# A change to a kernel

A Trainium2 kernel in raw Bass for eight cores. Each change is traced through the code before it is run; then its result is given, and at the end why.

## The inputs

From the reference program:

~~~python
D_MODEL = 1024
BATCH = 8
SEQ = 4096
DEPTH = 2
MEM_LEN = 256
BLOCK = 128
DIFF_HEADS = 8
DIFF_DK = 64
DIFF_DV = 2 * DIFF_DK
SWA_HEADS = 8
SWA_KV_HEADS = 2
SWA_HD = 64
WINDOW = 128
MEM_HEADS = 4
MEM_HD = 128
N_BRANCH = 3
D_FF = 2816
NEG_INF = -1e30
EPS = 1e-6
DIFF_QK_W = DIFF_HEADS * 2 * DIFF_DK
DIFF_V_W = DIFF_HEADS * DIFF_DV
SWA_Q_W = SWA_HEADS * SWA_HD
SWA_KV_W = SWA_KV_HEADS * SWA_HD
MEM_Q_W = MEM_HEADS * MEM_HD
GATE_W = N_BRANCH * D_MODEL
IN_SIZES = [DIFF_QK_W, DIFF_QK_W, DIFF_V_W, SWA_Q_W, SWA_KV_W, SWA_KV_W, MEM_Q_W, GATE_W]
IN_SPLITS = [int(v) for v in np.cumsum(IN_SIZES)[:-1]]
IN_W = int(sum(IN_SIZES))
kernel_name = "hybrid_gated_diffattn_swa_mem_macaron"
def setup_inputs(seed: int = 0) -> dict:
    key = jax.random.key(seed)
    ks = jax.random.split(key, 24)
    L, D, F = DEPTH, D_MODEL, D_FF
    def w(k, shape, fan_in):
        return jax.random.normal(k, shape, jnp.float32) * (fan_in ** -0.5)
    def gain(k, shape):
        return 1.0 + 0.01 * jax.random.normal(k, shape, jnp.float32)
    return {
        "x": jax.random.normal(ks[0], (BATCH, SEQ, D), jnp.float32),
        "mem": jax.random.normal(ks[1], (BATCH, MEM_LEN, D), jnp.float32),
        "ffn1_norm": gain(ks[2], (L, D)),
        "ffn1_wi": w(ks[3], (L, D, 2 * F), D),
        "ffn1_wo": w(ks[4], (L, F, D), F),
        "mix_norm": gain(ks[5], (L, D)),
        "w_in": w(ks[6], (L, D, IN_W), D),
        "diff_lambda": 0.1 * jax.random.normal(ks[7], (L, 4, DIFF_DK), jnp.float32),
        "diff_subnorm": gain(ks[8], (L, DIFF_DV)),
        "swa_sinks": 0.5 * jax.random.normal(ks[9], (L, SWA_HEADS), jnp.float32),
        "mem_norm": gain(ks[10], (L, D)),
        "w_mem_kv": w(ks[11], (L, D, 2 * MEM_Q_W), D),
        "w_br_diff": w(ks[12], (L, DIFF_V_W, D), DIFF_V_W),
        "w_br_swa": w(ks[13], (L, SWA_Q_W, D), SWA_Q_W),
        "w_br_mem": w(ks[14], (L, MEM_Q_W, D), MEM_Q_W),
        "w_out": w(ks[15], (L, D, D), D),
        "ffn2_norm": gain(ks[16], (L, D)),
        "ffn2_wi": w(ks[17], (L, D, 2 * F), D),
        "ffn2_wo": w(ks[18], (L, F, D), F),
        "final_norm": gain(ks[19], (D,)),
    }
~~~

## The kernel

This version passes the check below. Parts that the changes do not touch are left out, as marked.

~~~python
import math
import numpy as np
from contextlib import ExitStack
import concourse.bass as bass
import concourse.mybir as mybir
from concourse.bass_utils import run_bass_kernel_spmd
F32 = mybir.dt.float32
BF16 = mybir.dt.bfloat16
ALU = mybir.AluOpType
AF = mybir.ActivationFunctionType
D = 1024
S = 4096
# ... lines 13 to 18 left out
T = 512
NT = S // T
KC = D // 128
NJ = DFF // 128
NJP = NJ // 2
NEG = -30000.0
# ... lines 25 to 32 stand in the diff
V1W = 66
ENGS = ("pe", "act", "dve", "pool", "sp")
NDSEM = {"sp": 88, "pool": 44}
class Res:
    __slots__ = ("name", "writers", "readers", "base", "dead")
    def __init__(self, name="", base=()):
        self.name = name
        self.writers = []
        self.readers = []
        self.base = list(base)
        self.dead = False
# ... lines 44 to 48 left out
        self.dma = dma
# ... lines 50 to 52 left out
class Rec:
    def __init__(self, nc, stack):
        self.nc = nc
        self.ops = {e: [] for e in ENGS}
        self.esem = {e: stack.enter_context(nc.semaphore("s_" + e)) for e in ENGS if e != "sp"}
        self.dsem = {e: [stack.enter_context(nc.semaphore("d_%s%d" % (e, i))) for i in range(n)]
# ... lines 59 to 64 left out
    def op(self, eng, fn, reads=(), writes=(), dma=False, over=()):
        o = Op(eng, fn, dma)
        deps = {}
        def add(d, strong):
            if d is o:
                return
            k = id(d)
            if k not in deps or (strong and not deps[k][1]):
                deps[k] = (d, strong)
# ... lines 74 to 112 left out
    def plan(self):
        seen = {e: {} for e in ENGS}
        esem = set(id(s) for s in self.esem.values())
        for o in self.seq:
# ... lines 117 to 124 left out
            for k, (sem, val, d) in want.items():
                if any(x is not d and x.snap.get(k, 0) >= val for _, _, x in want.values()):
                    continue
                o.waits.append((sem, val))
            for k, (sem, val, d) in want.items():
# ... lines 130 to 134 left out
            if o.dma or o.needed:
                o.snap = {k: v for k, v in have.items() if k in esem}
            o.deps = None
    def emit(self):
# ... lines 139 to 150 left out
        with nc.Block() as block:
            def run(ename):
                def body(eng):
                    for o in self.ops[ename]:
# ... lines 155 to 159 left out
                        if o.dma:
                            ins.then_inc(o.tok[0], 16)
                        elif o.needed:
                            ins.then_inc(o.tok[0], 1)
# ... lines 164 to 172 left out
        self.res = res
        self.lo = lo
# ... lines 175 to 181 left out
        self.mir = False
        self.on_free = []
    def span(self, off, size, mir=None):
        mir = self.mir if mir is None else mir
        lo = TOT - off - size if mir else off
# ... lines 187 to 190 left out
    def alloc(self, off, size, name, mir=None):
        lo, hi = self.span(off, size, mir)
        assert lo % 4 == 0 and size % 4 == 0
        base = []
        keep = []
        for e in self.live:
            if e[0] < hi and lo < e[1]:
                assert e[3], ("in use", name, e[2].name)
                r = e[2]
                r.dead = True
                base += [(x, False) for x in r.readers] + [(w, True) for w in r.writers]
                if not r.writers:
                    base += list(r.base)
                if e[0] < lo:
                    keep.append([e[0], lo, r, True])
                if hi < e[1]:
                    keep.append([hi, e[1], r, True])
            else:
                keep.append(e)
        res = Res(name, base)
        keep.append([lo, hi, res, False])
        self.live = keep
        ap = self.big[:, lo // 2:hi // 2]
        return Buf(res, lo, hi, ap, ap.bitcast(F32))
    def free(self, *bufs):
        for b in bufs:
            for e in self.live:
                if e[2] is b.res:
                    e[3] = True
        for f in self.on_free:
            f()
class Loader:
    def __init__(self, mem):
        self.mem = mem
        self.q = []
    def add(self, off, size, fn, mir=None, ready=None):
        lo, hi = self.mem.span(off, size, mir)
        self.q.append((lo, hi, fn, ready))
    def pump(self):
        while self.q:
            lo, hi, fn, ready = self.q[0]
            if not self.mem.is_free(lo, hi) or (ready is not None and not ready()):
                return
            self.q.pop(0)
            fn()
class Ctx:
    pass
def mm_group(ps, pairs, start=True, stop=True, skip=False):
    def fn(e):
        ins = None
        n = len(pairs)
        for i, (l, r) in enumerate(pairs):
            ins = e.matmul(ps, lhsT=l, rhs=r, start=(start and i == 0), stop=(stop and i == n - 1),
                           skip_group_check=skip)
        return ins
    return fn
def build():
    nc = bass.Bass("TRN2", target_bir_lowering=False)
    stack = ExitStack()
# ... lines 250 to 252 left out
def _build(nc, stack):
    rec = Rec(nc, stack)
    g = Ctx()
    g.nc, g.rec = nc, rec
    def din(name, shape, dt=F32):
        return nc.dram_tensor(name, list(shape), dt, kind="ExternalInput").ap()
    def scr(name, shape, dt):
        return nc.dram_tensor(name, list(shape), dt, kind="Internal").ap()
# ... lines 261 to 265 left out
    g.w_mem_kv = din("w_mem_kv", [DEPTH, D, D])
    g.w_br_diff = din("w_br_diff", [DEPTH, D, D])
    g.w_br_swa = din("w_br_swa", [DEPTH, 512, D])
    g.w_br_mem = din("w_br_mem", [DEPTH, 512, D])
    g.w_out = din("w_out", [DEPTH, D, D])
    g.gains_d = din("gains", [9, D])
# ... lines 272 to 277 stand in the diff
    g.out = nc.dram_tensor("out", [S, D], F32, kind="ExternalOutput").ap()
    g.R = scr("R", [S, D], F32)
# ... lines 280 to 282 left out
    g.OS = scr("OS", [S, 512], BF16)
    g.OM = scr("OM", [S, 512], BF16)
# ... lines 285 to 293 left out
    g.r_OS = [Res("OS") for t in range(NT)]
    g.r_OM = [Res("OM") for t in range(NT)]
    g.r_W16 = {}
    def sb(name, shape, dt):
        return stack.enter_context(nc.sbuf_tensor(name, list(shape), dt))
    g.BIG = sb("BIG", [128, TOT // 2], BF16)
    g.mem = Mem(g.BIG)
    g.wl = Loader(g.mem)
    g.al = Loader(g.mem)
    g.mem.on_free = [g.wl.pump, g.al.pump]
    g.PS = stack.enter_context(nc.psum_tensor("PS", [128, 4096], F32))
    g.psum = [g.PS[:, i * 512:(i + 1) * 512] for i in range(8)]
    g.psr = [Res("ps%d" % i) for i in range(8)]
    g.W = {}
    g.rc = Res("const")
    g.cb = sb("cb", [128, NC16], BF16)
    g.r_id = Res("ident")
# ... lines 311 to 316 stand in the diff
    rec.op("dve", lambda e: e.memset(g.nhalf, -0.5), writes=[g.r_nh])
    g.qpat = sb("qpat_sb", [128, T], BF16)
    g.grow = [sb("grow%d" % i, [128, D], F32) for i in range(2)]
    g.r_grow = [Res("grow0"), Res("grow1")]
# ... lines 321 to 344 left out
    rec = g.rec
# ... lines 346 to 362 left out
        mem = g.mem
# ... lines 364 to 377 left out
        g, rec = self.g, self.g.rec
# ... lines 379 to 389 left out
OFF_FFN = {"xnT": (0, 8192), "hid": 16384, "sa": (38912, 40960), "rt": (43008, 47104, 51200), "junk": 55296,
           "xr": (57344, 59392), "wo": 61440, "wi": 106496}
def prologue(g):
    rec, mem, sm = g.rec, g.mem, g.small
    mem.mir = False
# ... lines 395 to 446 left out
    def scalars():
# ... lines 448 to 459 left out
        for l in range(DEPTH):
# ... lines 461 to 468 left out
            for i in range(2):
                rec.op("dve", lambda e, i=i, b=b: e.reduce_sum(out=sm[:, b + i:b + i + 1],
                                                               in_=lt.f32[:, i * 64:(i + 1) * 64],
                                                               axis=mybir.AxisListType.X),
# ... lines 473 to 475 left out
            rec.op("dve", lambda e, b=b, li=li: e.scalar_tensor_tensor(out=sm[:, b + 2:b + 3], in0=sm[:, b + 1:b + 2],
                                                                       scalar=-li, in1=sm[:, b:b + 1], op0=ALU.add,
                                                                       op1=ALU.subtract),
                   reads=[g.r_sm], writes=[g.r_sm])
            rec.op("act", lambda e, l=l: e.activation(out=sm[:, 40 + 8 * l:48 + 8 * l],
                                                      in_=sm[:, 40 + 8 * l:48 + 8 * l], func=AF.Exp),
# ... lines 482 to 490 stand in the diff
        mem.free(*(m0 + km + [lp, lt]))
    request_ffn(g, 0, 0, False, {3: first_rows, 7: rest})
def load_T(g, buf, src, t, r_src, nw, c0=0, nc8=8, n=T):
    assert len(r_src.writers) == nw, (r_src.name, t, len(r_src.writers), nw)
    out = buf.ap[:, c0 * n:(c0 + nc8) * n].rearrange("p (c n) -> p c n", c=nc8)
    g.rec.op("sp", lambda e: e.dma_start(out=out, in_=src, transpose=True) if t is None else
             e.dma_start(out=out, in_=src[t * T:(t + 1) * T, :], transpose=True),
             reads=[r_src], writes=[buf.res], dma=True)
def request_ffn(g, l, which, mir, between={}):
    rec, mem = g.rec, g.mem
# ... lines 501 to 537 left out
    rec = g.rec
# ... lines 539 to 559 left out
    rec, mem = g.rec, g.mem
    key = (l, which)
    first = l == 0 and which == 0
    last = l == DEPTH - 1 and which == 1
    mir = (l, which) in ((0, 1), (1, 0))
    mem.mir = mir
# ... lines 566 to 571 left out
    sa = [mem.alloc(o, 2048, "sa") for o in OFF_FFN["sa"]]
# ... lines 573 to 659 left out
    rec = g.rec
# ... lines 661 to 668 left out
O_WKD = 135168
O_MK = 139264
# ... lines 671 to 677 stand in the diff
O_MEMT = 189632
O_WMEM = (151616, 181440)
def request_mix(g, l):
    rec, mem = g.rec, g.mem
    mir = l == 1
    wv = g.w_in[l].rearrange("(c p) n -> p c n", p=128)
    wm = g.w_mem_kv[l].rearrange("(c p) n -> p c n", p=128)
    g.uT = [None] * NT
# ... lines 686 to 696 left out
        for kv in range(2):
# ... lines 698 to 717 left out
        g.uT[t] = b
# ... lines 719 to 721 left out
    for t in range(1, NT):
        g.al.add(O_UT + 8192 * (7 - t), 8192, lambda t=t: ut(t), mir,
                 ready=(lambda: len(g.r_XN[NT - 1].writers) == 4 and g.rows is None) if t == 7 else None)
    def wd(h):
        b = mem.alloc(6144 * (7 - h), 6144, "wdiff", mir)
        g.W[("wd", l, h)] = b
        v = b.ap.rearrange("p (a c n) -> p a c n", a=3, c=KC)
        for a in range(3):
# ... lines 730 to 737 stand in the diff
    mem.mir = mir
    g.al.pump()
    g.wl.pump()
# ... lines 741 to 747 stand in the diff
    QZ = [None, None]
    QM = [None, None]
# ... lines 750 to 764 stand in the diff
        return 6 + npj[0] % 2
    def Wsm(c, col, n=128):
        o = c * SM_W + col - DIFF_W
        return wsm.ap[:, o:o + n]
    def proj(t):
# ... lines 770 to 773 left out
        def q(cs):
            pi = pjbank()
            ps = g.psum[pi]
# ... lines 777 to 779 left out
            rec.op("dve", lambda e: e.tensor_scalar(out=QZ[b].ap[0:64, o:o + T], in0=ps[0:64, :], scalar1=0.125,
                                                    scalar2=None, op0=ALU.mult), reads=[g.psr[pi]], writes=[QZ[b].res])
            rec.op("act", lambda e: e.mul(out=QZ[b].ap[64:128, o + T:o + 2 * T], in_=ps[64:128, :], mul=0.125),
                   reads=[g.psr[pi]], writes=[QZ[b].res])
        def k(kv):
            pi = pjbank()
# ... lines 786 to 794 stand in the diff
            ub = g.uT[t].ap
            def mm(e):
                ins = None
                for blk in range(4):
                    for c in range(KC):
                        o = c * T + blk * 128
                        ins = e.matmul(ps[:, blk * 128:(blk + 1) * 128], lhsT=ub[:, o:o + 128], rhs=Wsm(c, 3712),
                                       start=(c == 0), stop=(c == KC - 1))
                return ins
# ... lines 804 to 807 left out
        def m(hm):
            pi = pjbank()
            ps = g.psum[pi]
            rec.op("pe", mm_group(ps, [(Wsm(c, 3840 + hm * 128), U(c)) for c in range(KC)]),
                   reads=[wsm.res, g.uT[t].res], writes=[g.psr[pi]])
            rec.op("act", lambda e: e.copy(out=QM[b].ap[:, hm * T:(hm + 1) * T], in_=ps), reads=[g.psr[pi]],
                   writes=[QM[b].res])
        for kv in range(2):
            out.append(lambda kv=kv: k(kv))
        out.append(v)
        for cs in range(4):
            out.append(lambda cs=cs: q(cs))
# ... lines 820 to 827 stand in the diff
    memT = g.memT
    for hm in range(4):
        pi = pjbank()
        ps = g.psum[pi]
        rec.op("pe", mm_group(ps[:, 0:MEM], [(WM(c, hm * 128, 128), memT.ap[:, c * MEM:(c + 1) * MEM]) for c in range(KC)]),
# ... lines 833 to 835 left out
    for mc in range(2):
        pi = pjbank()
        ps = g.psum[pi]
        rec.op("pe", mm_group(ps, [(memT.ap[:, c * MEM + mc * 128:c * MEM + (mc + 1) * 128], WM(c, 512, 512))
                                   for c in range(KC)]),
               reads=[wm[0].res, wm[1].res, memT.res], writes=[g.psr[pi]])
        rec.op("dve", lambda e, mc=mc, ps=ps: e.tensor_copy(out=mv3[:, 4 * mc:4 * mc + 4, 0:128],
                                                            in_=ps.rearrange("p (b n) -> p b n", n=128)),
# ... lines 844 to 857 stand in the diff
    def emit_qk(it, i, t):
        b = t % 2
        sb_i = i % 2
        Sb = g.psum[sb_i]
        p = P[i % 4]
        if it[0] == "s":
            _, qb, cs = it
            kv = cs // 2
            n = 4 * t + qb
# ... lines 867 to 900 stand in the diff
                                        QM[b].ap[:, hm * T:(hm + 1) * T])]),
                   reads=[mk.res, QM[b].res], writes=[g.psr[sb_i]])
            rec.op("act", lambda e: e.activation(out=p.ap, in_=Sb, func=AF.Exp, scale=128.0 ** -0.5),
                   reads=[g.psr[sb_i]], writes=[p.res])
    nob = [0]
    def emit_pv(it, i, t):
        p = P[i % 4]
        if it[0] == "s":
            _, qb, cs = it
            kv = cs // 2
            n = 4 * t + qb
            ws = (1,) if n == 0 else (0, 1)
# ... lines 913 to 942 left out
        else:
# ... lines 944 to 946 left out
            for half in range(2):
                bk = 2 + (nob[0] - 1 + half) % 4
                def pvm(e, half=half, bk=bk):
                    ins = None
                    for q2 in range(2):
                        qb = half * 2 + q2
                        ins = e.matmul(g.psum[bk][:, q2 * OR:(q2 + 1) * OR], lhsT=p.ap[:, qb * 128:(qb + 1) * 128],
# ... lines 954 to 957 left out
                if mc == 1:
                    den, r_den = denm[nden[1] % 2]
                    nden[1] += 1
                    o3 = g.psum[bk][:, 0:2 * OR].rearrange("p (h n) -> p h n", n=OR)
                    rec.op("dve", lambda e, o3=o3, den=den: e.reciprocal(out=den, in_=o3[:, :, 128]), reads=[g.psr[bk]],
                           writes=[r_den])
                    ov = omb.ap.rearrange("p (q n) -> p q n", q=4)[:, half * 2:half * 2 + 2, hm * 128:(hm + 1) * 128]
                    rec.op("dve", lambda e, o3=o3, ov=ov, den=den: e.tensor_tensor(
# ... lines 966 to 984 stand in the diff
                                                  in_=osb.ap.rearrange("p (q n) -> p q n", q=4)),
               reads=[osb.res], writes=[g.r_OS[t]], dma=True)
# ... lines 987 to 993 stand in the diff
O_PD = 170240
O_OSB = 178432
# ... lines 996 to 1001 left out
def ka_init(g, l, kb):
    rec, mem = g.rec, g.mem
    out = []
    for m in range(2):
        b = mem.alloc(O_KA + 16384 * kb + 8192 * m, 8192, "KA")
        lo = 64 * (1 - m)
        rec.op("pool", lambda e, b=b, lo=lo: e.memset(b.ap[lo:lo + 64, :], 0.0), writes=[b.res])
        rec.op("pool", lambda e, b=b, lo=lo: e.dma_start(out=b.ap[lo:lo + 3, :], in_=g.kpat_d[:, :]), writes=[b.res],
               dma=True, over=[b.res])
        out.append(b)
# ... lines 1012 to 1017 stand in the diff
    mem.mir = mir
# ... lines 1019 to 1025 stand in the diff
        rec.op("pool", lambda e, v3=v3: e.memset(v3[:, :, 128:VS], 1.0), writes=[Vh[b].res])
    Vr = [[Res("Vh", [(w, True) for w in Vh[b].res.writers]) for t in range(NT)] for b in range(2)]
    NQ = 3
    QA = [[mem.alloc(O_QA + 2048 * b + 1024 * m, 1024, "QA") for m in range(2)] for b in range(NQ)]
    for b in range(NQ):
        for m in range(2):
            lo = 64 * (1 - m)
# ... lines 1033 to 1039 left out
    rec.op("sp", lambda e: e.dma_start(out=g.dgain[:], in_=g.dsub_d[l].partition_broadcast(128)),
           writes=[g.r_dgain], dma=True)
    rec.op("dve", lambda e: e.tensor_scalar(out=g.dgain[:], in0=g.dgain[:], scalar1=1.0 - li, scalar2=None, op0=ALU.mult),
# ... lines 1043 to 1048 stand in the diff
    def O(r):
        o = (4 + r // 3) * 512 + (r % 3) * OR
        return g.PS[:, o:o + OR]
    def wd(h, a, c):
        o = a * 1024 + c * 128
        return g.W[("wd", l, h)].ap[:, o:o + 128]
    def pieces(h, t, pis=(PJ, PJ, PJ)):
        kb = h % 2
        qb = (h * NT + t) % NQ
# ... lines 1058 to 1113 stand in the diff
        for qt in range(NT):
            for kb in range(4 * (qt + 1)):
# ... lines 1116 to 1131 stand in the diff
            f()
    pre = precast_ops(g, l, 1) + (precast_ops(g, l + 1, 0) if l + 1 < DEPTH else [])
# ... lines 1134 to 1137 left out
    def pv(h, qt, kb, pb):
        hb = h % 2
        j0 = max(kb - 4 * qt, 0)
        for bk in range(3):
# ... lines 1142 to 1144 left out
            def mm(e, rs_=rs_):
                ins = None
                for r in rs_:
                    j, m = r // 2, r % 2
                    ins = e.matmul(O(r), lhsT=Pd[pb].ap[:, m * T + j * 128:m * T + (j + 1) * 128],
                                   rhs=Vh[hb].ap[:, kb * VS:kb * VS + OR], start=(kb == 0 and r % 3 == 0),
                                   stop=(kb == 4 * qt + j), skip_group_check=True)
                return ins
# ... lines 1153 to 1164 left out
    def epilogue(h, qt):
# ... lines 1166 to 1205 left out
        pending.append((nst[0] + 4, e3))
        pending.append((nst[0] + 6, lambda: e4((0, 1))))
        pending.append((nst[0] + 7, lambda: e4((2, 3))))
    nst = [0]
    queue = []
    for i, (h, qt, kb) in enumerate(steps):
# ... lines 1212 to 1217 stand in the diff
        qb = (h * NT + qt) % NQ
        dl = kb - 4 * qt
        c0 = 128 * dl if dl > 0 else 0
        def qk(e):
            ins = None
            for m in range(2):
                Sb = Sslot[sl][:, m * T:(m + 1) * T]
                ins = e.matmul(Sb[:, c0:T], lhsT=KA[hb][m].ap[:, kb * 128:(kb + 1) * 128], rhs=QA[qb][m].ap[:, c0:T],
                               start=True, stop=(dl < 0), skip_group_check=True)
                if dl >= 0:
                    ins = e.matmul(Sb[:, c0:c0 + 128], lhsT=g.identb, rhs=g.tri, start=False, stop=True,
                                   skip_group_check=True)
            return ins
        rec.op("pe", mk_qk(KA, QA, Sslot, g, hb, sl, qb, kb, dl, c0),
               reads=[KAr[hb][kb // 4], QA[qb][0].res, QA[qb][1].res, g.rc], writes=r_S[sl])
        bias = 2.0 ** (-(h + 1)) * 128.0 * dl
        rec.op("act", lambda e, pb=pb, c0=c0, bias=bias, sl=sl: e.activation(
            out=Pd[pb].ap.rearrange("p (m n) -> p m n", m=2)[:, :, c0:T],
            in_=Sslot[sl].rearrange("p (m n) -> p m n", m=2)[:, :, c0:T], func=AF.Exp, bias=bias),
# ... lines 1237 to 1244 stand in the diff
        if len(queue) > LAG:
            pv(*queue.pop(0))
    while queue:
        nst[0] += 1
        pv(*queue.pop(0))
# ... lines 1250 to 1253 left out
    for kb in range(2):
# ... lines 1255 to 1263 left out
def mk_qk(KA, QA, Sslot, g, hb, sl, qb, kb, dl, c0):
    def qk(e):
        ins = None
        for m in range(2):
            Sb = Sslot[sl][:, m * T:(m + 1) * T]
            ins = e.matmul(Sb[:, c0:T], lhsT=KA[hb][m].ap[:, kb * 128:(kb + 1) * 128], rhs=QA[qb][m].ap[:, c0:T],
                           start=True, stop=(dl < 0), skip_group_check=True)
            if dl >= 0:
                ins = e.matmul(Sb[:, c0:c0 + 128], lhsT=g.identb, rhs=g.tri, start=False, stop=True,
# ... lines 1273 to 1283 stand in the diff
OFF_M2 = {"rt": (165888, 169984, 174080, 184320), "junk": 178176, "xr": (180224, 182272)}
def request_merge(g, l):
    rec, mem = g.rec, g.mem
    mir = l == 1
# ... lines 1288 to 1296 left out
    def br(oc):
        b = mem.alloc(O_BR[oc], 4096, "br", mir)
        g.W[("br", l, oc)] = b
        v = b.ap.rearrange("p (k n) -> p k n", n=128)
        for k0, nk, src in ((0, 8, g.w_br_diff), (8, 4, g.w_br_swa), (12, 4, g.w_br_mem)):
            sv = src[l].rearrange("(k p) n -> p k n", p=128)
            rec.op("pool", lambda e, k0=k0, nk=nk, sv=sv: e.dma_start(out=v[:, k0:k0 + nk, :],
                                                                      in_=sv[:, :, oc * 128:(oc + 1) * 128]),
                   writes=[b.res], dma=True)
    def wo():
        b = mem.alloc(O_M2WO, 16384, "m2wo", mir)
        g.W[("m2wo", l)] = b
        sv = g.w_out[l].rearrange("(k p) n -> p k n", p=128)
        for k0 in (0, 4):
            rec.op("pool", lambda e, k0=k0: e.dma_start(
                out=b.ap.rearrange("p (k n) -> p k n", k=8)[:, k0:k0 + 4, :], in_=sv[:, k0:k0 + 4, :]),
# ... lines 1313 to 1324 stand in the diff
        g.mu[0] = mem.alloc(O_U[0], 8192, "mu", mir)
        load_T(g, g.mu[0], g.XN, 0, g.r_XN[0], 4)
    def od0():
        g.mod[0] = mem.alloc(O_ODT[0], 8192, "mod", mir)
        load_T(g, g.mod[0], g.OD, 0, g.r_OD[0], 8 * (l + 1) if False else 8)
# ... lines 1330 to 1335 stand in the diff
    mem.mir = mir
    g.al.pump()
# ... lines 1338 to 1348 stand in the diff
    rows = Rows(g, OFF_M2, 4)
    mg = [mem.alloc(O_MG + 1024 * k, 1024, "mg") for k in range(8)]
# ... lines 1351 to 1358 left out
        for br in range(3):
# ... lines 1360 to 1371 left out
        for br, k0, nk, src, o in ((0, 0, 8, mod[b], 0), (1, 8, 4, mos[b], 0), (2, 12, 4, mos[b], 4)):
# ... lines 1373 to 1375 left out
        for br in range(3):
# ... lines 1377 to 1384 left out
    for t in range(NT):
        b = t % 2
        lastt = t == NT - 1
        if t + 1 < NT:
# ... lines 1389 to 1395 stand in the diff
            branches(t, oc, sgs)
            if lastt:
                mem.free(g.W[("br", l, oc)], g.W[("wg", l, oc)])
            if oc + 1 < KC:
                sgs = gates(t, oc + 1)
            elif t + 1 < NT:
# ... lines 1402 to 1407 stand in the diff
            mem.mir = mir
            load_T(g, g.xn[0], g.XN, 0, g.r_XN[0], 4)
# ... lines 1410 to 1429 left out
    mem.free(*([mu[1], mod[1], mos[1], wob] + mg + sg + mm_ + rows.bufs()))
    g.rows = None
def make_consts():
    c = np.zeros((128, NC16), np.float32)
    j = np.arange(128)[:, None].astype(np.float64)
# ... lines 1435 to 1451 stand in the diff
    shared = {
        "ffn1_wi": f(inp["ffn1_wi"]), "ffn2_wi": f(inp["ffn2_wi"]),
# ... lines 1454 to 1457 left out
        "gains": np.stack([n1[0], mx[0], n2[0], n1[1], mx[1], n2[1], f(inp["final_norm"]), mn[0], mn[1]]),
        "dsub": f(inp["diff_subnorm"]),
# ... lines 1460 to 1466 stand in the diff
        m["x"] = f(inp["x"][b])
        m["mem"] = f(inp["mem"][b])
        maps.append(m)
# ... lines 1470 to 1472 left out
    res = run_bass_kernel_spmd(nc, make_in_maps(inp), core_ids=list(range(NB)))
    return np.stack([np.asarray(r["out"]) for r in res.results], axis=0).astype(np.float32)
~~~

## The check

Each version is built for the chip and then run in the instruction-level simulator with its race detector on. The run must end, and the outputs must be finite and agree with the reference within bounds. A version can fail by a data race, a semaphore race, a deadlock, NaN or inf, wrong values, a read of memory that it has not written, or a refusal by the build. The simulator fills memory that was never written with NaN and refuses most reads of bytes that still belong to an earlier tile.

## Change 1, to the kernel above

~~~diff
--- before.py
+++ after.py
@@ -25,8 +25,9 @@
 DIFF_W = 3072
 WIN_A = 4352
 SM_W = WIN_A - DIFF_W
-C_IDENT, C_TRI, C_SWAMB = 0, 128, 256
-NC16 = 2304
+C_IDENT, C_TRI, C_SWM = 0, 128, 256
+NC16 = 768
+BIGP = 3.0e38
 TOT = 196608
 VS = 130
 OR = 129
@@ -272,6 +273,8 @@
     g.cf32_d = din("cf32", [128, NC16])
     g.qpat_d = din("qpat", [3, T])
     g.kpat_d = din("kpat", [3, S])
+    g.qs_d = din("qs", [2, 5, 8, T])
+    g.kss_d = din("kss", [2, 5, 2, T])
     g.dsub_d = din("dsub", [DEPTH, 128])
     g.dlam_d = din("diff_lambda", [DEPTH, 256])
     g.sinks_d = din("swa_sinks", [DEPTH, 8])
@@ -311,6 +314,7 @@
     rec.op("pool", lambda e: e.dma_start(out=g.cb[:, 0:128], in_=g.cf32_d[:, 0:128]), writes=[g.r_id], dma=True)
     g.identb = g.cb[:, C_IDENT:C_IDENT + 128]
     g.tri = g.cb[:, C_TRI:C_TRI + 128]
+    g.swm = g.cb[:, C_SWM:C_SWM + 512]
     g.small = sb("small", [128, 64], F32)
     g.nhalf = g.small[:, 60:64]
     g.r_nh = Res("nhalf")
@@ -482,9 +486,8 @@
                    reads=[g.r_sm], writes=[g.r_sm])
     def rest():
         scalars()
-        for f, w in ((128, 1024), (1152, NC16 - 1152)):
-            rec.op("pool", lambda e, f=f, w=w: e.dma_start(out=g.cb[:, f:f + w], in_=g.cf32_d[:, f:f + w]),
-                   reads=[g.r_id], writes=[g.rc], dma=True)
+        rec.op("pool", lambda e: e.dma_start(out=g.cb[:, 128:NC16], in_=g.cf32_d[:, 128:NC16]), reads=[g.r_id],
+               writes=[g.rc], dma=True)
         for lo in (0, 64):
             rec.op("pool", lambda e, lo=lo: e.dma_start(out=g.qpat[lo:lo + 3, :], in_=g.qpat_d[:, :]), writes=[g.rc],
                    dma=True)
@@ -671,7 +674,7 @@
 O_MV = 141312
 O_QZ = 143424
 O_QM = 159808
-O_KD = 168000
+O_KD = (168000, 0, 4096, 8192)
 O_V1 = 174144
 O_P = 177344
 O_OSM = 181440
@@ -730,8 +733,9 @@
             c0 = a * 1024 + h * 128
             rec.op("pool", lambda e, a=a, c0=c0: e.dma_start(out=v[:, a, :, :], in_=wv[:, :, c0:c0 + 128]),
                    writes=[b.res], dma=True)
+    g.swa_t = 0
     for h in range(8):
-        g.wl.add(6144 * (7 - h), 6144, lambda h=h: wd(h), mir)
+        g.wl.add(6144 * (7 - h), 6144, lambda h=h: wd(h), mir, ready=lambda h=h: g.swa_t >= min(h + 2, 6))
 def swa_mem(g, l):
     rec, mem, sm = g.rec, g.mem, g.small
     mir = l == 1
@@ -741,7 +745,14 @@
     wsm, wkd = g.W[("wsm", l)], g.W[("wkd", l)]
     esink = sm[:, 40 + 8 * l:48 + 8 * l]
     P = [mem.alloc(O_P + 1024 * i, 1024, "P") for i in range(4)]
-    KD = [mem.alloc(O_KD + 2048 * i, 2048, "KD") for i in range(3)]
+    KD = [[mem.alloc(o + 2048 * e, 2048, "KD") for e in range(2)] for o in O_KD]
+    def kd_init(i):
+        for hh in range(2):
+            b, lo = KD[i][hh], 64 * (1 - hh)
+            rec.op("dve", lambda e, b=b, lo=lo: e.memset(b.ap[lo:lo + 64, :], 0.0), writes=[b.res])
+            rec.op("pool", lambda e, b=b, lo=lo, i=i: e.dma_start(
+                out=b.ap[lo:lo + 5, :].rearrange("p (k n) -> p k n", k=2), in_=g.kss_d[i % 2]), writes=[b.res], dma=True,
+                over=[b.res])
     V1 = [mem.alloc(O_V1 + 1056 * i, 1056, "V1") for i in range(3)]
     mk = mem.alloc(O_MK, 2048, "mk")
     mv = mem.alloc(O_MV, 2080, "mv")
@@ -750,15 +761,25 @@
     def qalloc(b):
         QZ[b] = mem.alloc(O_QZ + 8192 * b, 8192, "QZ")
         QM[b] = mem.alloc(O_QM + 4096 * b, 4096, "QM")
+    def qinit(b):
         q4 = QZ[b].ap.rearrange("p (c e n) -> p c e n", c=4, e=2)
         rec.op("dve", lambda e: e.memset(q4[64:128, :, 0, :], 0.0), writes=[QZ[b].res])
         rec.op("dve", lambda e: e.memset(q4[0:64, :, 1, :], 0.0), writes=[QZ[b].res])
+        for e2 in range(2):
+            lo = 64 * (1 - e2)
+            rec.op("pool", lambda e, e2=e2, lo=lo: e.dma_start(
+                out=q4[lo:lo + 5, :, e2, :], in_=g.qs_d[b].rearrange("r (c e) n -> r c e n", e=2)[:, :, e2, :]),
+                writes=[QZ[b].res], dma=True, over=[QZ[b].res])
     qalloc(0)
-    for i in range(3):
-        v3 = V1[i].ap.rearrange("p (b n) -> p b n", n=V1W)
-        rec.op("dve", lambda e, v3=v3: e.memset(v3[:, :, 64:66], 1.0), writes=[V1[i].res])
     mv3 = mv.ap.rearrange("p (b n) -> p b n", n=VS)
-    rec.op("dve", lambda e: e.memset(mv3[:, :, 128:130], 1.0), writes=[mv.res])
+    def inits():
+        kd_init(0)
+        qinit(0)
+        for i in range(3):
+            v3 = V1[i].ap.rearrange("p (b n) -> p b n", n=V1W)
+            rec.op("dve", lambda e, v3=v3: e.memset(v3[:, :, 64:66], 1.0), writes=[V1[i].res])
+        rec.op("dve", lambda e: e.memset(mv3[:, :, 128:130], 1.0), writes=[mv.res])
+        kd_init(1)
     npj = [0]
     def pjbank():
         npj[0] += 1
@@ -786,9 +807,11 @@
             ps = g.psum[pi]
             rec.op("pe", mm_group(ps, [(wkd.ap[:, c * 256 + kv * 128:c * 256 + (kv + 1) * 128], U(c)) for c in range(KC)]),
                    reads=[wkd.res, g.uT[t].res], writes=[g.psr[pi]])
-            kd = KD[t % 3]
-            rec.op("dve", lambda e: e.tensor_copy(out=kd.ap[:, kv * T:(kv + 1) * T], in_=ps), reads=[g.psr[pi]],
-                   writes=[kd.res])
+            for hh in range(2):
+                kd, lo = KD[t % 4][hh], 64 * hh
+                rec.op("dve", lambda e, kd=kd, lo=lo: e.tensor_copy(out=kd.ap[lo:lo + 64, kv * T:(kv + 1) * T],
+                                                                    in_=ps[lo:lo + 64, :]),
+                       reads=[g.psr[pi]], writes=[kd.res])
         def v():
             pi = pjbank()
             ps = g.psum[pi]
@@ -820,8 +843,10 @@
         for hm in range(4):
             out.append(lambda hm=hm: m(hm))
         return out
-    for f in proj(0):
+    for i, f in enumerate(proj(0)):
         f()
+        if i == 4:
+            inits()
     wm = [g.W[("wmem", l, 0)], g.W[("wmem", l, 1)]]
     def WM(c, o, n):
         return wm[c // 4].ap[:, (c % 4) * D + o:(c % 4) * D + o + n]
@@ -844,14 +869,17 @@
                reads=[g.psr[pi]], writes=[mv.res])
     mem.free(wm[0], wm[1], memT)
     qalloc(1)
+    qinit(1)
+    kd_init(2)
+    kd_init(3)
     osb = mem.alloc(O_OSM, 4096, "osb")
     omb = mem.alloc(O_OSM + 4096, 4096, "omb")
     dens = [(sm[:, 32 + 4 * i:36 + 4 * i], Res("den")) for i in range(2)]
     denm = [(sm[:, 8 + 2 * i:10 + 2 * i], Res("denm")) for i in range(2)]
     nden = [0, 0]
     nit = [0]
-    def kblk(kv, n):
-        return KD[(n // 4) % 3].ap[:, kv * T + (n % 4) * 128:kv * T + (n % 4 + 1) * 128]
+    def kblk(kv, n, hh):
+        return KD[(n // 4) % 4][hh].ap[:, kv * T + (n % 4) * 128:kv * T + (n % 4 + 1) * 128]
     def vblk(kv, n):
         o = ((n % 4) * 2 + kv) * V1W
         return V1[(n // 4) % 3].ap[:, o:o + 65]
@@ -867,34 +895,23 @@
             ws = (1,) if n == 0 else (0, 1)
             def qk(e):
                 ins = None
-                first = True
                 for hh in range(2):
                     for w in ws:
                         o = cs * 1024 + hh * T + qb * 128
-                        ins = e.matmul(Sb[:, hh * 256 + w * 128:hh * 256 + (w + 1) * 128], lhsT=kblk(kv, n - 1 + w),
-                                       rhs=QZ[b].ap[:, o:o + 128], start=first, stop=False, skip_group_check=True)
-                        first = False
-                mb = C_SWAMB + 2 * cs * 256
-                if n == 0:
-                    for hh in range(2):
-                        ins = e.matmul(Sb[:, hh * 256 + 128:hh * 256 + 256], lhsT=g.identb,
-                                       rhs=g.cb[:, mb + hh * 256 + 128:mb + hh * 256 + 256], start=False, stop=(hh == 1),
-                                       skip_group_check=True)
-                else:
-                    ins = e.matmul(Sb, lhsT=g.identb, rhs=g.cb[:, mb:mb + 512], start=False, stop=True,
-                                   skip_group_check=True)
+                        ins = e.matmul(Sb[:, hh * 256 + w * 128:hh * 256 + (w + 1) * 128], lhsT=kblk(kv, n - 1 + w, hh),
+                                       rhs=QZ[b].ap[:, o:o + 128], start=(hh == 0 and w == ws[0]),
+                                       stop=(hh == 1 and w == 1), skip_group_check=True)
                 return ins
-            rd = [QZ[b].res, KD[(n // 4) % 3].res, g.rc]
+            rd = [QZ[b].res] + [x.res for x in KD[(n // 4) % 4]]
             if n > 0:
-                rd.append(KD[((n - 1) // 4) % 3].res)
+                rd += [x.res for x in KD[((n - 1) // 4) % 4]]
             rec.op("pe", qk, reads=rd, writes=[g.psr[sb_i]])
+            pa, sa, ma = p.ap, Sb, g.swm
             if n == 0:
-                rec.op("act", lambda e: e.activation(out=p.ap.rearrange("p (a b) -> p a b", a=2)[:, :, 128:256],
-                                                     in_=Sb.rearrange("p (a b) -> p a b", a=2)[:, :, 128:256],
-                                                     func=AF.Exp), reads=[g.psr[sb_i]], writes=[p.res])
-            else:
-                rec.op("act", lambda e: e.activation(out=p.ap, in_=Sb, func=AF.Exp), reads=[g.psr[sb_i]],
-                       writes=[p.res])
+                pa, sa, ma = [x.rearrange("p (a b) -> p a b", a=2)[:, :, 128:256] for x in (pa, sa, ma)]
+            rec.op("act", lambda e: e.activation(out=pa, in_=sa, func=AF.Exp), reads=[g.psr[sb_i]], writes=[p.res])
+            rec.op("dve", lambda e: e.tensor_tensor(out=pa, in0=pa, in1=ma, op=ALU.min), reads=[p.res, g.rc],
+                   writes=[p.res])
         else:
             _, hm, mc = it
             rec.op("pe", mm_group(Sb, [(mk.ap[:, hm * MEM + mc * 128:hm * MEM + (mc + 1) * 128],
@@ -966,19 +983,24 @@
                         out=ov, in0=o3[:, :, 0:128], in1=den.unsqueeze(2).to_broadcast([128, 2, 128]),
                         op=ALU.mult), reads=[g.psr[bk], r_den], writes=[omb.res])
     for t in range(NT):
+        g.swa_t = t
+        g.wl.pump()
         items = [("s", qb, cs) for qb in range(4) for cs in range(4)] + [("m", hm, mc) for hm in range(4) for mc in range(2)]
         fill = proj(t + 1) if t + 1 < NT else []
         nf = len(fill)
         if t == NT - 1:
             mem.free(wsm, wkd)
             att_begin(g, l)
+            fill = [lambda t2=t2: first_keys(g, l, t2, pjbank()) for t2 in range(NT)]
+            nf = NT
         for i, it in enumerate(items):
             emit_qk(it, nit[0] + i, t)
             while fill and (nf - len(fill)) * 22 <= i * nf:
                 fill.pop(0)()
-            if i >= 1:
-                emit_pv(items[i - 1], nit[0] + i - 1, t)
-        emit_pv(items[-1], nit[0] + len(items) - 1, t)
+            if i >= 2:
+                emit_pv(items[i - 2], nit[0] + i - 2, t)
+        for i in (len(items) - 2, len(items) - 1):
+            emit_pv(items[i], nit[0] + i, t)
         nit[0] += len(items)
         r0 = t * T
         rec.op("sp", lambda e, r0=r0: e.dma_start(out=g.OS[r0:r0 + T, :].rearrange("(q p) n -> p q n", p=128),
@@ -987,7 +1009,7 @@
         rec.op("sp", lambda e, r0=r0: e.dma_start(out=g.OM[r0:r0 + T, :].rearrange("(q p) n -> p q n", p=128),
                                                   in_=omb.ap.rearrange("p (q n) -> p q n", q=4)),
                reads=[omb.res], writes=[g.r_OM[t]], dma=True)
-    mem.free(*(P + KD + V1 + QZ + QM + [mk, mv, osb, omb]))
+    mem.free(*(P + [x for k in KD for x in k] + V1 + QZ + QM + [mk, mv, osb, omb]))
 O_KA = 114688
 O_VH = 147456
 O_QA = 164096
@@ -1012,6 +1034,18 @@
     return out
 def att_begin(g, l):
     g.KA = [ka_init(g, l, 0), None]
+    g.KAr = [ka_res(g.KA[0]), None]
+def ka_res(ka):
+    return [Res("KA", [(w, True) for m in range(2) for w in ka[m].res.writers]) for t in range(NT)]
+def first_keys(g, l, t, pi):
+    rec = g.rec
+    w, u, ps = g.W[("wd", l, 0)], g.uT[t], g.psum[pi]
+    rec.op("pe", mm_group(ps, [(w.ap[:, 1024 + c * 128:1024 + (c + 1) * 128], u.ap[:, c * T:(c + 1) * T])
+                               for c in range(KC)]), reads=[w.res, u.res], writes=[g.psr[pi]])
+    for m in range(2):
+        rec.op("dve", lambda e, m=m: e.tensor_copy(
+            out=g.KA[0][m].ap[64 * m:64 * m + 64, t * T:(t + 1) * T], in_=ps[64 * m:64 * m + 64, :]),
+            reads=[g.psr[pi]], writes=[g.KAr[0][t]])
 def diff_attention(g, l):
     rec, mem, sm = g.rec, g.mem, g.small
     mir = l == 1
@@ -1019,7 +1053,8 @@
     li = 0.8 - 0.6 * math.exp(-0.3 * l)
     g.KA[1] = ka_init(g, l, 1)
     KA = g.KA
-    KAr = [[Res("KA", [(w, True) for m in range(2) for w in KA[kb][m].res.writers]) for t in range(NT)] for kb in range(2)]
+    g.KAr[1] = ka_res(KA[1])
+    KAr = g.KAr
     Vh = [mem.alloc(O_VH + 8320 * b, 8320, "Vh") for b in range(2)]
     for b in range(2):
         v3 = Vh[b].ap.rearrange("p (k n) -> p k n", n=VS)
@@ -1043,6 +1078,7 @@
            reads=[g.r_dgain], writes=[g.r_dgain])
     lam = sm[:, l * 4 + 2:l * 4 + 3]
     PJ = 7
+    NPC = 5
     qhead = [None] * NQ
     Sslot = [g.PS[:, 0:1024], g.PS[:, 1024:2048]]
     r_S = [[g.psr[0], g.psr[1]], [g.psr[2], g.psr[3]]]
@@ -1058,56 +1094,55 @@
         u = g.uT[t]
         w = g.W[("wd", l, h)]
         out = []
-        def kq(a, p):
+        def unit(a, mms, drain, skip):
             pi = pis[a]
-            ps = g.psum[pi]
-            rec.op("pe", mm_group(ps, [(wd(h, a, c), u.ap[:, c * T:(c + 1) * T]) for c in (2 * p, 2 * p + 1)],
-                                  start=(p == 0), stop=(p == 3)), reads=[w.res, u.res], writes=[g.psr[pi]])
-            if p < 3:
-                return
-            if a == 1:
+            cut = [round(len(mms) * i / NPC + 0.001) for i in range(NPC + 1)]
+            def piece(i):
+                part = mms[cut[i]:cut[i + 1]]
+                def mm(e):
+                    ins = None
+                    for o, l, r, st, sp in part:
+                        ins = e.matmul(g.psum[pi][:, o:o + r.shape[-1]], lhsT=l, rhs=r, start=st, stop=sp,
+                                       skip_group_check=skip)
+                    return ins
+                rec.op("pe", mm, reads=[w.res, u.res], writes=[g.psr[pi]])
+                if i == NPC - 1:
+                    drain(g.psum[pi], pi)
+            return [lambda i=i: piece(i) for i in range(NPC)]
+        def k_out(ps, pi):
+            for m in range(2):
+                rec.op("dve", lambda e, m=m: e.tensor_copy(
+                    out=KA[kb][m].ap[64 * m:64 * m + 64, t * T:(t + 1) * T], in_=ps[64 * m:64 * m + 64, :]),
+                    reads=[g.psr[pi]], writes=[KAr[kb][t]])
+        def q_out(ps, pi):
+            if qhead[qb] != h:
+                qhead[qb] = h
                 for m in range(2):
-                    rec.op("dve", lambda e, m=m: e.tensor_copy(
-                        out=KA[kb][m].ap[64 * m:64 * m + 64, t * T:(t + 1) * T], in_=ps[64 * m:64 * m + 64, :]),
-                        reads=[g.psr[pi]], writes=[KAr[kb][t]])
-            else:
-                if qhead[qb] != h:
-                    qhead[qb] = h
-                    for m in range(2):
-                        lo = 64 * (1 - m)
-                        rec.op("dve", lambda e, m=m, lo=lo: e.tensor_scalar(
-                            out=QA[qb][m].ap[lo:lo + 3, :], in0=g.qpat[lo:lo + 3, :], scalar1=2.0 ** (-(h + 1)),
-                            scalar2=None, op0=ALU.mult), reads=[g.rc], writes=[QA[qb][m].res], over=[QA[qb][m].res])
-                for m in range(2):
-                    rec.op("dve", lambda e, m=m: e.tensor_scalar(out=QA[qb][m].ap[64 * m:64 * m + 64, :],
-                                                                 in0=ps[64 * m:64 * m + 64, :], scalar1=0.125,
-                                                                 scalar2=None, op0=ALU.mult),
-                           reads=[g.psr[pi]], writes=[QA[qb][m].res])
-                if h == 7:
-                    mem.free(u)
-                if t == 7:
-                    mem.free(w)
-        def vp(p):
-            pi = pis[2]
-            ps = g.psum[pi]
-            blk = p
-            def mm(e):
-                ins = None
-                for c in range(KC):
-                    ins = e.matmul(ps[:, blk * 128:(blk + 1) * 128], lhsT=u.ap[:, c * T + blk * 128:c * T + (blk + 1) * 128],
-                                   rhs=wd(h, 2, c), start=(c == 0), stop=(c == KC - 1), skip_group_check=True)
-                return ins
-            rec.op("pe", mm, reads=[w.res, u.res], writes=[g.psr[pi]])
-            if p == 3:
-                dst = Vh[kb].ap.rearrange("p (k n) -> p k n", n=VS)[:, 4 * t:4 * t + 4, 0:128]
-                rec.op("dve", lambda e: e.tensor_copy(out=dst, in_=ps.rearrange("p (k n) -> p k n", n=128)),
-                       reads=[g.psr[pi]], writes=[Vr[kb][t]])
-        for p in range(4):
-            out.append(lambda p=p: kq(1, p))
-        for p in range(4):
-            out.append(lambda p=p: vp(p))
-        for p in range(4):
-            out.append(lambda p=p: kq(0, p))
+                    lo = 64 * (1 - m)
+                    rec.op("dve", lambda e, m=m, lo=lo: e.tensor_scalar(
+                        out=QA[qb][m].ap[lo:lo + 3, :], in0=g.qpat[lo:lo + 3, :], scalar1=2.0 ** (-(h + 1)),
+                        scalar2=None, op0=ALU.mult), reads=[g.rc], writes=[QA[qb][m].res], over=[QA[qb][m].res])
+            for m in range(2):
+                rec.op("dve", lambda e, m=m: e.tensor_scalar(out=QA[qb][m].ap[64 * m:64 * m + 64, :],
+                                                             in0=ps[64 * m:64 * m + 64, :], scalar1=0.125,
+                                                             scalar2=None, op0=ALU.mult),
+                       reads=[g.psr[pi]], writes=[QA[qb][m].res])
+            if h == 7:
+                mem.free(u)
+            if t == 7:
+                mem.free(w)
+        def v_out(ps, pi):
+            dst = Vh[kb].ap.rearrange("p (k n) -> p k n", n=VS)[:, 4 * t:4 * t + 4, 0:128]
+            rec.op("dve", lambda e: e.tensor_copy(out=dst, in_=ps.rearrange("p (k n) -> p k n", n=128)),
+                   reads=[g.psr[pi]], writes=[Vr[kb][t]])
+        def kq_mm(a):
+            return [(0, wd(h, a, c), u.ap[:, c * T:(c + 1) * T], c == 0, c == KC - 1) for c in range(KC)]
+        v_mm = [(b * 128, u.ap[:, c * T + b * 128:c * T + (b + 1) * 128], wd(h, 2, c), c == 0, c == KC - 1)
+                for b in range(4) for c in range(KC)]
+        if h > 0:
+            out += unit(1, kq_mm(1), k_out, False)
+        out += unit(2, v_mm, v_out, True)
+        out += unit(0, kq_mm(0), q_out, False)
         return out
     steps = []
     for h in range(8):
@@ -1116,16 +1151,18 @@
                 steps.append((h, qt, kb))
     HS = 144
     LEAD = 50
+    idle = [0]
     fill = []
     for h in range(8):
         for t in range(NT):
             due = h * HS + 2 * t * (t + 1)
             for i, f in enumerate(pieces(h, t)) if not (h == 0 and t < 3) else ():
-                plan = min(h * HS - LEAD + (t * 12 + i) * HS / 96.0, due - 14 + i)
-                if i >= 8:
+                un, k = i // NPC + (h == 0), i % NPC
+                plan = h * HS - LEAD + (t * 3 + un) * (NPC + 1) + k
+                if un == 2:
                     hp, tp = (h, t - NQ) if t >= NQ else (h - 1, t - NQ + NT)
                     plan = max(plan, hp * HS + 2 * (tp + 1) * (tp + 2))
-                fill.append((plan, due, h, t, f))
+                fill.append((plan, due, k, t, f))
     n0 = 0
     for t in range(3):
         for f in pieces(0, t, ((3 * t) % 4, (3 * t + 1) % 4, (3 * t + 2) % 4)):
@@ -1212,6 +1249,7 @@
         nst[0] = i
         while fill and fill[0][1] <= i:
             fill.pop(0)[4]()
+            idle[0] = i + 1
         hb = h % 2
         sl = i % 2
         pb = i % NPD
@@ -1237,8 +1275,11 @@
             reads=r_S[sl], writes=[Pd[pb].res])
         while pending and pending[0][0] <= i:
             pending.pop(0)[1]()
-        if fill and fill[0][0] <= i:
-            fill.pop(0)[4]()
+        if fill and fill[0][0] <= i and (fill[0][2] > 0 or idle[0] <= i):
+            f = fill.pop(0)
+            f[4]()
+            if f[2] == NPC - 1:
+                idle[0] = i + 2
         if pre and (npre - len(pre)) * (6 * HS) <= i * npre:
             pre.pop(0)()
         queue.append((h, qt, kb, pb))
@@ -1273,11 +1314,11 @@
                                skip_group_check=True)
         return ins
     return qk
-O_BR = (81920, 86016, 73728, 77824, 65536, 69632, 106496, 110592)
+O_BR = (81920, 86016, 73728, 77824, 65536, 69632, 188416, 192512)
 O_M2WO = 90112
 O_U = (49152, 114688)
 O_ODT = (57344, 122880)
-O_OSMT = (188416, 131072)
+O_OSMT = (106496, 131072)
 O_MG = 139264
 O_SG = 147456
 O_M = 159744
@@ -1313,12 +1354,12 @@
                 writes=[b.res], dma=True)
     for oc in range(7):
         g.wl.add(6144 * (7 - oc), 6144, lambda oc=oc: wg(oc), mir)
-    for oc in (6, 7):
-        g.wl.add(O_BR[oc], 4096, lambda oc=oc: br(oc), mir)
     g.wl.add(O_M2WO, 16384, wo, mir)
     for oc in range(6):
         g.wl.add(O_BR[oc], 4096, lambda oc=oc: br(oc), mir)
     g.wl.add(0, 6144, lambda: wg(7), mir)
+    for oc in (6, 7):
+        g.wl.add(O_BR[oc], 4096, lambda oc=oc: br(oc), mir)
     g.mu = [None, None]
     g.mod = [None, None]
     def u0():
@@ -1330,6 +1371,14 @@
     g.od_epoch = l
     g.al.add(O_ODT[0], 8192, od0, mir, ready=lambda: len(g.r_OD[0].writers) == 8 and not g.r_OD[0].readers)
     g.al.add(O_U[0], 8192, u0, mir)
+    g.mos = [None, None]
+    def os0():
+        g.mos[0] = mem.alloc(O_OSMT[0], 8192, "mos", mir)
+        load_osm(g, g.mos[0], 0)
+    g.al.add(O_OSMT[0], 8192, os0, mir)
+def load_osm(g, b, t):
+    load_T(g, b, g.OS, t, g.r_OS[t], 1, 0, 4)
+    load_T(g, b, g.OM, t, g.r_OM[t], 1, 4, 4)
 def merge(g, l):
     rec, mem = g.rec, g.mem
     mir = l == 1
@@ -1338,11 +1387,7 @@
     g.wl.pump()
     kg = g.load_gain(("ffn2", l))
     mu, mod = g.mu, g.mod
-    mos = [mem.alloc(O_OSMT[0], 8192, "mos"), None]
-    def lo(b, t):
-        load_T(g, mos[b], g.OS, t, g.r_OS[t], 1, 0, 4)
-        load_T(g, mos[b], g.OM, t, g.r_OM[t], 1, 4, 4)
-    lo(0, 0)
+    mos = g.mos
     mu[1] = mem.alloc(O_U[1], 8192, "mu")
     mod[1] = mem.alloc(O_ODT[1], 8192, "mod")
     mos[1] = mem.alloc(O_OSMT[1], 8192, "mos")
@@ -1389,7 +1434,7 @@
             nb = (t + 1) % 2
             load_T(g, mu[nb], g.XN, t + 1, g.r_XN[t + 1], 4)
             load_T(g, mod[nb], g.OD, t + 1, g.r_OD[t + 1], 8)
-            lo(nb, t + 1)
+            load_osm(g, mos[nb], t + 1)
         rb = [rows.load(g.R[t * T + s * 128:t * T + (s + 1) * 128, :], [g.r_R[t][s]]) for s in range(2)]
         sgs = pre
         for oc in range(KC):
@@ -1402,6 +1447,7 @@
                 pre = gates(t + 1, 0)
         if t == NT - 2:
             mem.free(mu[0], mod[0], mos[0])
+        if lastt:
             g.xn = [None, None]
             mem.mir = not mir
             g.xn[0] = mem.alloc(OFF_FFN["xnT"][0], 8192, "xnT")
@@ -1435,17 +1481,21 @@
     i = np.arange(128)[None, :].astype(np.float64)
     c[:, C_IDENT:C_IDENT + 128] = np.eye(128)
     c[:, C_TRI:C_TRI + 128] = np.where(j > i, NEG, 0.0)
-    for h in range(8):
-        sl = 2.0 ** (-(h + 1))
-        prev = np.where(j > i, -sl * (i + 128 - j), NEG)
-        cur = np.where(j <= i, -sl * (i - j), NEG)
-        c[:, C_SWAMB + h * 256: C_SWAMB + h * 256 + 128] = prev
-        c[:, C_SWAMB + h * 256 + 128: C_SWAMB + (h + 1) * 256] = cur
+    tri = np.where(j > i, 0.0, BIGP)
+    prev = np.where(j > i, BIGP, 0.0)
+    c[:, C_SWM:C_SWM + 512] = np.concatenate([prev, tri, prev, tri], axis=1)
     il = np.arange(T)
     qpat = np.stack([-(il - il % 2), -(il % 2), np.ones(T)]).astype(np.float32)
     ks = np.arange(S)
     kpat = np.stack([np.ones(S), np.ones(S), ks % 128]).astype(np.float32)
-    return c, qpat, kpat
+    qs = np.zeros((2, 5, 8, T), np.float32)
+    kss = np.zeros((2, 5, 2, T), np.float32)
+    for p in range(2):
+        kss[p] = np.stack([np.ones(T), np.ones(T), il - il % 128, il % 128, np.full(T, p)])[:, None, :]
+        for h in range(8):
+            qs[p, :, h] = 2.0 ** (-(h + 1)) * np.stack([-(il - il % 128) - 512.0 * p, -(il % 128), np.ones(T), np.ones(T),
+                                                        np.full(T, 512.0 if p else -512.0)])
+    return c, qpat, kpat, qs, kss
 def make_in_maps(inp):
     f = lambda a: np.ascontiguousarray(np.asarray(a, dtype=np.float32))
     n1, mx, n2, mn = f(inp["ffn1_norm"]), f(inp["mix_norm"]), f(inp["ffn2_norm"]), f(inp["mem_norm"])
@@ -1460,7 +1510,7 @@
         "diff_lambda": f(inp["diff_lambda"]).reshape(DEPTH, 256),
         "swa_sinks": f(inp["swa_sinks"]),
     }
-    shared["cf32"], shared["qpat"], shared["kpat"] = make_consts()
+    shared["cf32"], shared["qpat"], shared["kpat"], shared["qs"], shared["kss"] = make_consts()
     maps = []
     for b in range(NB):
         m = dict(shared)
~~~

### Trace

1. Hunks in order.
 - Constants: the eight-head bias table becomes one 512-column mask `swm`; `NC16` 768; `BIGP`. New DRAM `qs` [2,5,8,T] and `kss` [2,5,2,T]. One constant DMA covers columns 128:768.
 - `O_KD` becomes four offsets, each holding two 2048-byte buffers; `wd` loads gain a `ready` on `g.swa_t`.
 - `swa_mem`: `kd_init`, `qinit`, `inits`; `k(kv)` drains into two halves; scores carry the bias in spare rows; a DVE `min` masks P; PV lags by two.
 - `first_keys` computes head 0's K during the last window tile into `KA[0]`.
 - - `pieces` splits each projection it emits into 5 parts, by default on bank 7; the fill plan and `idle` are new.
 - Merge: `O_BR[6:8]` and `O_OSMT[0]` trade places, `os0` is loaded through `g.al`, and `xn[0]` is allocated at the last tile.

2. Constants: 128+128+512 = 768 matches `NC16`. `BIGP` 3.0e38 lies below the bf16 maximum (about 3.39e38), so it stays finite. `swm` is [prev, tri, prev, tri], with prev keeping j>i and tri keeping j<=i, the same sets as the removed `prev`/`cur` tables, and in the same w order as `hh * 256 + w * 128`.

3. Bias arithmetic. The dot product of the five rows is slope*(-q - 512*pq + k + pk*(512 if pq else -512)).
 - pq=0, pk=0 gives k-q.
 - pq=0, pk=1 gives k-q-512, right for the previous tile.
 - pq=1, pk=1 gives k-q.
 - pq=1, pk=0 gives k-q-512.
 Tile t uses `QZ[t % 2]` and `KD[t % 4]`, whose pattern is `kss_d[i % 2]`, so parity agrees. Block parts are multiples of 128 up to 896 and residues are at most 127, both times powers of two, so bf16 holds them exactly.

4. Are the spare rows in the right halves? For e=0, Q sits in partitions 0:64 and the pattern in 64:69; `KD[..][0]` has keys in 0:64 and the pattern at `64 * (1 - hh)` = 64. For e=1 both swap. The other rows are zeroed on both operands by memset. Head index 2c+e in `(c e)` matches `cs * 1024 + hh * T`. DMA shapes: destination [5,4,512] against `qs_d[b]` sliced to [5,4,512], and [5,2,512] for K. The fp32-to-bf16 cast is issued from Pool; the Trainium skill's DMA page places casts there.

5. Overflow before the mask? A masked current-block entry has a bias of at most 0.5*127 = 63.5 plus a modest score; exp stays finite in bf16, and min with 0 gives 0. Kept entries pass under 3e38. For n=0 only columns 128:256 of each half are computed, activated and masked, and the removed code also used `ws = (1,)`. The start flag falls on the first matmul of the bank; later ones find clear bits and overwrite, as the PSUM page of the Trainium skill describes.

6. Init order. `inits()` runs after i==4, when k(0), k(1), v, q(0) and q(1) have already written. Does a memset wipe data? `kd_init` clears `lo = 64 * (1 - hh)` while k writes `64 * hh`. `qinit` clears 64:128 of e=0 and 0:64 of e=1; q writes the opposite halves. The V1 ones go to columns 64:66; v's drain is in omitted lines 804-807, so its exact columns are not shown. Each pattern DMA carries `over=[...]`, the form `ka_init` already uses for a DMA on top of a memset. KD[1] is ready before proj(1); KD[2], KD[3] and QZ[1] are initialised before the tile loop.

7. KD reuse: during tile t, k(t+1) overwrites KD[(t+1)%4], last read at tile t-2. The copies touch only key halves, so patterns persist. The reads list both halves of both tiles involved.

8. P: act writes `p`, the DVE reads and writes it with `reads=[p.res, g.rc]`, and PE reads it two items later. P has four slots; item i+4 rewrites slot i after pv(i) was emitted at i+2. The last two items are flushed each tile with indices `nit[0] + i`.

9. Space: KD[0] is 168000..172096, below V1 at 174144. KD[1..3] fill 0..12288, exactly wd(7) and wd(6). Could those weights be loaded first? `ready` is `swa_t >= min(h+2, 6)`, and `swa_t` is 0 until the tiles, so KD takes the range. wd(0) at 43008 arrives at t=2, wd(4) at t=6; wd(6) and wd(7) then wait on `is_free`. The final free marks every KD buffer before pumping, so all `g.W` entries exist when `pieces` evaluates `wd(h, a, c)`. The FFN's own xnT release lies in omitted lines.

10. `first_keys`: at t=7 `att_begin` allocates KA[0] at 114688..131072 over the freed `wsm`. `KAr[0]` takes KA's writers as strong bases, so the copies wait for the memset and DMA. Eight fills against 24 items: the last needs i*8 >= 7*22, so i=20. uT is freed only at h==7. Banks 6/7 go through `g.psr`.

11. `pieces`: 8 matmuls cut at 0,2,3,5,6,8; 32 cut at 0,6,13,19,26,32; every matmul is issued once in order. V's start per block clears bank bits, but earlier blocks are finished. Could units mix in bank 7? The printed list is appended and popped in order, and `due` pops take the head too. Head 0 emits only V and Q, with `un = i // 5 + 1`, so `un == 2` remains Q. Q plans are held to the end of the tile three back, and `due` is later than that, so QA is not overwritten in emission before its readers. For t=7, plans run h*144+76 to +93 against due +112. KA[h%2] begins refilling at h*144-50, after head h-2 ended at (h-1)*144; V follows.

12. Merge: `os0` follows od0 and u0 in `g.al`; 106496..114688 is uT[0]'s range, freed at h=7, so OS already has this layer's one writer, and od0's readiness blocks an early run. BR 6,7 occupy 188416..196608, starting where rt's last buffer ends (184320+4096). Does xn[0], mirrored at 188416, collide? It moved under `if lastt:`, after the oc loop where `mem.free(g.W[("br", l, oc)], ...)` released both. mos[0] is still freed at NT-2, after its last use at t=6. `precast_ops` is not printed, so any use of 188416 there is not shown.

13. Weighing: no printed line yields a fault. The riskiest new access is the KD buffers lying in weight space; the `ready` condition together with `is_free` closes it, and the xn move closes the merge overlap. The version is expected to pass, with residual risk in the omitted tracker and release lines.

Verdict before the run: it passes the check (chance of passing: 85 in 100).

### Result

The version failed with a data race.

~~~text
RaceCondition: Single-core race (core 0)
WRITE(BIG) without proper synchronization with prior op READ(BIG) which is PE instruction #6480, but this WRITE is only synchronized with PE instructions through #6460.
Prior Instruction I-7330 :  PE Matmult out=[dt.float32@PS_set+3584:[[4096, 128], [1, 512]]] in=[dt.bfloat16@BIG_set+38400:[[98304, 128], [1, 512]], dt.bfloat16@BIG_set+22912:[[98304, 128], [1, 128]]] start_tensor_calc=False stop_tensor_calc=False tile_size=(128, 128) tile_position=(0, 0) 
Current Instruction I-73894 : DVE TensorCopy out=[dt.bfloat16@BIG_set+38400:[[98304, 64], [1, 512]]] in=[dt.float32@PS_set+3072:[[4096, 64], [1, 512]]]  update:S[s_dve]++1
~~~

## Trying a fix

The DVE write at element 38400 is byte 76800. The PE read, bank 7 (3584), takes `uT[4]` chunk 3 with weights at byte 45824, which is `wd(0)` at 43008 plus 1024 + 384 elements: layer 0's `first_keys` for t=4. The write drains bank 6 (3072), partitions 0:64: `first_keys` for t=3, m=0. Its target should be 114688 + 3072 = 117760. But 76800 is 73728 + 3072, and 73728 = 196608 - 114688 - 8192 is layer 1's mirrored `KA[0][0]`. The lambda reads `g.KA[0][m]` only when operations are emitted, after layer 1's `att_begin` has replaced `g.KA`. Its dependencies were recorded for layer 0's buffer. A repair can bind the buffers when the operation is recorded. `k_out` is safe through its local `KA`; the other printed new lambdas recorded by `rec.op` use locals or unchanging arrays.

~~~diff
--- before.py
+++ after.py
@@ -1041,9 +1041,10 @@
     rec = g.rec
     w, u, ps = g.W[("wd", l, 0)], g.uT[t], g.psum[pi]
+    ka = g.KA[0]
     rec.op("pe", mm_group(ps, [(w.ap[:, 1024 + c * 128:1024 + (c + 1) * 128], u.ap[:, c * T:(c + 1) * T])
                                for c in range(KC)]), reads=[w.res, u.res], writes=[g.psr[pi]])
     for m in range(2):
         rec.op("dve", lambda e, m=m: e.tensor_copy(
-            out=g.KA[0][m].ap[64 * m:64 * m + 64, t * T:(t + 1) * T], in_=ps[64 * m:64 * m + 64, :]),
+            out=ka[m].ap[64 * m:64 * m + 64, t * T:(t + 1) * T], in_=ps[64 * m:64 * m + 64, :]),
             reads=[g.psr[pi]], writes=[g.KAr[0][t]])
 def diff_attention(g, l):
~~~

Each call of `first_keys` now keeps its own layer's pair, so layer 0 writes 114688 to 131072, the range whose readers and writers `KAr[0]` records, and no longer touches `uT[4]`. No allocation, instruction count or wait changes. The remaining risk is a second fault that the early race hid, in the spare-row patterns, the longer lag or the merge loads. Those index and space checks come out right on the printed lines. Chance of passing: 88 in 100.

The patched version passed the check.

The pass confirms that the misplaced copy was the fault the run stopped on; it proves no untouched hunk singly, and the patched version was not run on a chip. The patch cures the fault: it adds no wait and gives up no overlap. No other printed place needs mending.

## Why change 1 failed

The deciding rule comes from the code. `Rec.op` stores a lambda and `emit` runs it after recording, so a name not bound when it is recorded is read late, while `reads` and `writes` are evaluated at once. The two then name different buffers if the attribute is reassigned between.

Before the change these lines were protected: the key copies stood only in `diff_attention`, behind the local `KA = g.KA`, which a new list in `g.KA` does not alter.

A chip would be harmed too (not run): the code writes keys over live input, and layer 0's head-0 key rows in `KA[0]` are never filled by these copies.

The trace in hindsight. Step 10 stopped short. "`att_begin` allocates KA[0] at 114688..131072" is true of layer 0, and "the copies wait for the memset and DMA" is true of the recorded waits. The false part is the assumption beneath them, also in step 1's "into `KA[0]`", that the address in the lambda is the buffer alive at recording. Three printed facts tell otherwise: `lambda e, m=m: e.tensor_copy(` leaves `g.KA` free; `emit` walks `self.ops` only afterwards; `g.KA = [ka_init(g, l, 0), None]` runs again for l=1 with the layout mirrored. A neighbouring lambda shows the need: `ka_init` binds `b=b`.

Step 13's "no printed line yields a fault" falls with it. Step 11 also miscounts: the t=7 plans run from h*144+76 to +92, since (21+2)*6+4-50 = 92, not +93. That slip does not affect its conclusion.

To carry over. When a change adds a recorded lambda that reads a shared attribute or variable that is reassigned before emission, check whether the attribute is bound at recording or read at emission, and compute the address it has by then.
